# A change to a kernel

A Trainium2 kernel in raw Bass. Each change is traced through the code before it is run; then its result is given, and at the end why.

## The inputs

From the reference program:

~~~python
D_MODEL = 1024
BATCH = 1
SEQ = 256
DEPTH = 2
HEAD_DIM = 64
ROPE_THETA = 10000.0
EPS = 1e-6
Q_BLOCK = 128
A_HEADS = 4
MOBA_BLOCK = 256
MOBA_TOPK = 3
B_HEADS = 8
B_KV_HEADS = 2
WINDOW = 128
C_HEADS = 4
C_HALF = HEAD_DIM // 2
N_BRANCH = 3
D_FF = 2816
CONV_W = 3
A_W = A_HEADS * HEAD_DIM
B_QW = B_HEADS * HEAD_DIM
B_KVW = B_KV_HEADS * HEAD_DIM
C_W = C_HEADS * HEAD_DIM
IN_SIZES = (A_W, A_W, A_W, B_QW, B_KVW, B_KVW, C_W, C_W, C_W, N_BRANCH * D_MODEL)
IN_COLS = sum(IN_SIZES)
SPLIT_POINTS = tuple(np.cumsum(IN_SIZES)[:-1].tolist())
RWKV_HEADS = 8
RWKV_HEAD_DIM = 64
RWKV_WIDTH = RWKV_HEADS * RWKV_HEAD_DIM
DECAY_LORA = 64
AAA_LORA = 64
GATE_LORA = 128
RWKV_GN_EPS = 64e-5
RWKV_COLS = 3 * RWKV_WIDTH + DECAY_LORA + AAA_LORA + GATE_LORA
CONF_WIDTH = 256
CONF_CONV_WIDTH = 31
CONF_COLS = 2 * CONF_WIDTH
SHORT_WIDTH = 256
SHORT_CONV_WIDTH = 3
SHORT_COLS = 3 * SHORT_WIDTH
N_BRANCHES = 3
GATE_COLS = N_BRANCHES * D_MODEL
N_EXPERTS = 8
TOP_K = 2
def setup_inputs(seed=0):
    out = dict(first_inputs(seed))
    for name, value in second_inputs(seed + 1).items():
        if name != "x":
            out[name + "_2"] = value
    return out
def setup_inputs(seed=0):
    import zlib
    import numpy as np
    out = dict(_drawn_inputs(seed))
    spreads = {}
    factors = {'qn_a': 7.883,
     'kn_a': 8.0,
     'qn_b': 8.0,
     'kn_b': 8.0,
     'sinks': 7.046,
     'qn_c': 3.396,
     'kn_c': 3.256,
     'subln': 3.274,
     'conv_b': 4.725,
     'rwkv_w2_2': 8.0,
     'rwkv_a0_2': 5.546,
     'rwkv_k_k_2': 43.535,
     'rwkv_k_a_2': 7.489,
     'rwkv_ln_g_2': 30.483,
     'rwkv_ln_b_2': 29.517,
     'conf_dw_b_2': 5.206,
     'conf_ln_g_2': 21.696,
     'conf_ln_b_2': 23.408}
    for name, (base, spread) in spreads.items():
        noise = np.random.default_rng([zlib.crc32(name.encode()), seed]).standard_normal(out[name].shape)
        drawn = base * np.exp(spread * noise) if base else spread * noise
        out[name] = __import__('jax').numpy.asarray(drawn.astype(out[name].dtype))
    for name, factor in factors.items():
        out[name] = (out[name] * factor).astype(out[name].dtype)
    return out
~~~

## The kernel

This version passes the check below. Parts that the changes do not touch are left out, as marked.

~~~python
from contextlib import ExitStack
import numpy as np
import concourse.bass as bass
from concourse import mybir
F32 = mybir.dt.float32
F32R = mybir.dt.float32r
ALU = mybir.AluOpType
ACT = mybir.ActivationFunctionType
AX = mybir.AxisListType
P = 128
SEQ = 256
TB = SEQ // P
D = 1024
KT = D // P
DEPTH = 2
FF = 2816
FJ = FF // 256
N_EXP = 8
MORE = 3
UNIT = 2048
HD = 64
# ... lines 22 to 36 left out
FFN = 3 * FJ
MIX2_0 = DEPTH * LAYER1
FFN_0 = MIX2_0 + MIX2
MIX2_1 = FFN_0 + FFN
MOE_0 = MIX2_1 + MIX2
N_UNITS = MOE_0 + N_EXP * FFN
# ... lines 43 to 48 stand in the diff
    order = []
    for j in range(FJ):
# ... lines 51 to 66 left out
        self.at = [i % early if i < turnover else (i - turnover) % late for i in range(FFN)]
# ... lines 68 to 71 left out
    def last_user(self, i):
        b = self.at[i % FFN]
        return next(u for u in range(i - 1, i - 1 - FFN, -1) if self.at[u % FFN] == b)
# ... lines 75 to 84 left out
HOME = homes()
MOE_SLOT = Rotation(MOE_RING, MOE_RING_LATE, MOE_TURNOVER)
MOE_PART = Rotation(MOE_SPLIT, MOE_SPLIT_LATE, MOE_SPLIT_TURNOVER)
# ... lines 88 to 90 left out
        self.at, self.size = {}, 0
    def add(self, name, width):
        self.at[name] = (self.size, width)
# ... lines 94 to 112 left out
PAR = param_names()
# ... lines 114 to 116 left out
        self.sem, self.known, self.where = sem, known, where
        self.now, self.steps, self.kind, self.start = 0, {}, "once", 0
    def done(self, *key):
        key = self._named(key)
        self.now += 1
        self.steps[key] = (self.kind, self.now - self.start)
        return self.sem, 1
    def _value(self, kind, n, lag=0):
        if kind == "once":
            return n
        base, per = self.known.get("base", 1), self.known.get("per", 1)
# ... lines 128 to 132 left out
    def of(self, *key):
        last = self._named(key)
        key = last if last in self.steps or last in self.known else key
        return self.sem, self._value(*(self.steps.get(key) or self.known.get(key, ("once", 1))))
    def before(self, *key):
        return self.sem, self._value(*self.known.get(key, ("turn", 1)), lag=1)
    def last(self):
        return self.sem, self._value(self.kind, self.now - self.start)
    def same(self, key, as_key):
        self.steps[self._named(key)] = self.steps[self._named(as_key)]
    def enter(self):
        self.kind, self.start = "turn", self.now
# ... lines 145 to 149 left out
        self.kind, self.start = "after", self.now
        self.where["turn"], self.where["last"] = self.where["turns"], True
def emit(nc, known, stream, par_d, cst_d, rows_d, x_d, out_d, n_stages):
    turn_rows_d = nc.dram_tensor("turn_rows", (SEQ, D), F32).ap()
    slot_rows_d = nc.dram_tensor("slot_rows", (N_EXP - 1 + MORE + 1, P, D), F32).ap()
    ctx = ExitStack()
    with ctx:
        def sb(name, width):
            return ctx.enter_context(nc.sbuf_tensor(name, [P, -(-width // 8) * 8], F32))[:, 0:width]
        where = {"turn": None, "turns": None, "last": False}
        def steps(name):
            return Steps(ctx.enter_context(nc.semaphore(name)), known.get(name, {}), where)
# ... lines 162 to 167 stand in the diff
        group_rows = sb("group_rows", 2 * 512)
        xres = sb("xres", TB * D)
# ... lines 170 to 177 left out
        Z = sb("Z", 21504)
        z_at = nc.sbuf_base - 4 * 21504
        def rounded(name, at, width, base=None):
            return nc.alloc_sbuf_tensor_at(name, [P, width], F32R, offset=(z_at if base is None else base) + 4 * at)[:, :]
# ... lines 182 to 233 left out
        banks = [ctx.enter_context(nc.psum_tensor(f"bank{i}", [P, 512], F32))[:, :] for i in range(8)]
# ... lines 235 to 237 left out
        def ct(name, i=0, n=None):
            a, w = CST.at[name]
            return cst[:, a + i:a + (w if n is None else i + n)]
        small_at = {}
        def sm(name, width):
            if name not in small_at:
                used = sum(w for _, w in small_at.values())
                assert used + width <= 512
                small_at[name] = (used, width)
            a, w = small_at[name]
            return small[:, a:a + w]
        s_swapped = [ctx.enter_context(nc.semaphore(f"halves_swapped{b}")) for b in range(2)]
        T = steps("matmul_done")
        A = steps("scalar_done")
# ... lines 252 to 257 stand in the diff
        s_x = [ctx.enter_context(nc.semaphore(f"x{tb}_loaded")) for tb in range(TB)]
        s_norm_rows = ctx.enter_context(nc.semaphore("norm_rows_loaded"))
        s_group_rows = ctx.enter_context(nc.semaphore("group_rows_loaded"))
# ... lines 261 to 279 left out
        def moe_slot(i):
            b = MOE_SLOT.at[i]
            return home(b) if b < RING else (yT, xT)[b - RING]
# ... lines 283 to 300 left out
        def ffn_tile(kind, j):
# ... lines 302 to 307 stand in the diff
        for h in range(4):
# ... lines 309 to 414 left out
        xr = xres.rearrange("p (b n) -> p b n", b=TB)
# ... lines 416 to 423 left out
        y_hi, y_lo = rounded("y_hi", 1024, D, gates_at), rounded("y_lo", 1024 + D, D, gates_at)
        pick = gates[:, 3072:3328].rearrange("p (b n) -> p b n", b=TB)
        pickw = gates[:, 3328:3584].rearrange("p (b n) -> p b n", b=TB)
        pickT = rounded("pickT", 3584, TB * P, gates_at)
        pickw_sum = gates[:, 3840:4096]
# ... lines 429 to 431 left out
        def slot_table(name):
            a, w = slot_tables[name]
            return sm("gsum", 16)[:, 0:w] if name == "slot_share" else gates[:, 5120 + a:5120 + a + w]
        slot_rows = [[gates[:, 5120:5120 + D], Z[:, 12288:12288 + D]], [gates[:, a:a + D] for a in (1024, 1024 + D)]]
        xe_hi, xe_lo = (rounded(n, a, KT * P).rearrange("p (k n) -> p k n", k=KT)
                        for n, a in (("xe_hi", 13440), ("xe_lo", 14464)))
        hT_hi, hT_lo = (rounded(n, a, 512).rearrange("p (b n) -> p b n", b=2) for n, a in (("hT_hi", 15488), ("hT_lo", 16000)))
# ... lines 439 to 445 stand in the diff
        conf = Z[:, 3584:4608].rearrange("p (t n) -> p t n", n=SEQ)
# ... lines 447 to 461 left out
        stmp = Z[:, 20992:21504]
# ... lines 463 to 476 left out
        def grow(v, shape, axis):
            return v.unsqueeze(axis).broadcast_to(shape)
# ... lines 479 to 482 left out
        def _(sp):
# ... lines 484 to 519 left out
            if n_stages == 4:
                def load(i, expert):
                    sp.dma_start(moe_slot(i), stream[expert * FFN + (MOE_0 + i)]).then_inc(s_moe_slot[MOE_SLOT.at[i]], 16)
# ... lines 523 to 527 left out
                def turn(n, peeled, expert, next_expert=None):
# ... lines 529 to 535 stand in the diff
                        else:
                            sp.wait_ge(*V.before("moe_lo", user % FFN))
# ... lines 538 to 562 stand in the diff
            if n_stages >= 3:
                sp.wait_ge(*G.of("final"))
            sp.wait_ge(s_out, 32)
        @block.tensor
        def _(pe):
# ... lines 568 to 575 left out
                    t = nc.tensor.transpose(turn_bank(k)[:, at:at + P], src[:, tb, k * P:(k + 1) * P], ct("ident"))
# ... lines 577 to 747 left out
                                r = nc.tensor.transpose(banks[7][:, at], wide_norms[:, at], ct("ident"))
# ... lines 749 to 752 left out
                            r = nc.tensor.transpose(banks[3][:, tb * P:(tb + 1) * P], vb_rows[:, tb * P:(tb + 1) * P], ct("ident"))
# ... lines 754 to 1078 left out
            if n_stages == 4:
                mixer(1, MIX2_1)
                sel = sm("tables", 6 * 24).rearrange("p (t c) -> p t c", t=6)[:, 0:2, :]
# ... lines 1082 to 1087 left out
                for k in range(KT):
                    for tb in range(TB):
                        r = mm(banks[2 + k // 4][:, (k % 4) * P:(k % 4 + 1) * P], xr[:, tb, k * P:(k + 1) * P],
                               pick[:, tb, :], start=(tb == 0), stop=(tb == TB - 1))
                    if k % 4 == 3:
# ... lines 1093 to 1101 stand in the diff
                        i = MOE_UNIT[(kind, j)]
                        if i >= 2:
                            pe.wait_ge(*V.of("moe_lo", i))
                        else:
                            pe.wait_ge(*(V.of("first_lo", i) if peeled else V.before("moe_lo", i)))
                        for q in range(4):
                            k = q + 4 * (kind == "far")
# ... lines 1109 to 1116 stand in the diff
                            pe.wait_ge(*V.of("hT", j - 1))
                        for c in range(2):
# ... lines 1119 to 1130 stand in the diff
                        for c, half in order:
# ... lines 1132 to 1141 left out
                    for j in range(FJ):
                        if j == 0:
                            pe.wait_ge(*(V.of("xe0", 0) if peeled else V.before("xe", 0)))
                        elif j >= 2:
                            pe.wait_ge(*V.of("moe_hidden", j - 2))
                        up("near", j)
# ... lines 1148 to 1162 stand in the diff
                                r = mm(banks[7][:, 256:257], pick[:, tb, :], ct("token", tb, 1), start=(tb == 0), stop=(tb == TB - 1))
# ... lines 1164 to 1169 stand in the diff
                            if k % 4 == 3:
# ... lines 1171 to 1188 left out
        def _(sc):
# ... lines 1190 to 1611 left out
            if n_stages == 4:
# ... lines 1613 to 1625 left out
                def turn(n, peeled, last=False):
                    where["turn"] = n
                    order = moe_order()
                    def hT(j):
                        sc.wait_ge(*T.of("turned_hidden", j))
                        if j >= 2:
                            sc.wait_ge(*T.of("moe_down", j - 2))
# ... lines 1633 to 1638 stand in the diff
                            act_(y_rows[:, half:half + 1], ct("ones", 0, 1), ACT.Copy).then_inc(*A.done("y", half))
                        else:
                            sc.wait_ge(*T.before("moe_down", FJ - 1))
                            act_(y_rows[:, at], banks[half], ACT.Copy).then_inc(*A.done("y", half))
                    for i in range(2, FFN + 2):
                        at = i % FFN
                        if i < FFN or not last:
                            sc.wait_ge(*(moe_loaded(i, n) if i < FFN else moe_loaded(i - FFN, n + 1)))
                            user = MOE_PART.last_user(i)
# ... lines 1648 to 1653 left out
                        if kind == "far":
                            sc.wait_ge(*T.of("moe_far", j))
                            if j >= 2:
                                sc.wait_ge(*V.of("moe_hidden", j - 2))
# ... lines 1658 to 1676 stand in the diff
                load_turns(sc)
                with sc.Fori(1, where["turns"]) as n:
                    turn(n, False)
# ... lines 1680 to 1685 stand in the diff
                for tb in range(TB):
                    layer_norm_sum("ln2", 1, tb)
        @block.vector
        def _(ve):
            where["last"] = False
            v = nc.vector
            def own():
                ve.wait_ge(*V.last())
# ... lines 1694 to 2173 left out
                v.tensor_tensor(flat(a_), flat(kk), flat(t2), ALU.mult).then_inc(*V.done("at", l))
# ... lines 2175 to 2300 left out
                        v.tensor_tensor(invs[0][:, hs, :], other, grow(ct("near"), [P, 4, 64], 1), ALU.mult)\
# ... lines 2302 to 2374 left out
                            v.tensor_tensor(stmp, flat(state), banks[3], ALU.add).then_inc(*V.done("stmp", l, c))
# ... lines 2376 to 2433 left out
            if n_stages == 4:
# ... lines 2435 to 2473 left out
                v.tensor_tensor(wgt[:, :, 0:8], wv, grow(sm("wsum", 2), [P, TB, 8], 2), ALU.mult)\
                    .then_inc(*V.done("weights"))
# ... lines 2476 to 2487 stand in the diff
                one_hot(pick, 0, "sel", "pick0")
                first_split(1)
                def xe_low(ready, key):
                    for i in range(2):
# ... lines 2492 to 2526 stand in the diff
                                           in1=y_hi[:, at].bitcast(F32), op0=ALU.mult, op1=ALU.subtract).then_inc(*key)
# ... lines 2528 to 2544 stand in the diff
                        ve.wait_ge(*L.last())
                        v.tensor_tensor(row, row, over, ALU.add).then_inc(*L.done("slot_row"))
# ... lines 2547 to 2564 left out
                def add_slot_rows(tb, step):
# ... lines 2566 to 2568 left out
                    if step == 0:
                        ve.wait_ge(*A.of("scaled_rows", tb))
                        v.scalar_tensor_tensor(out=first, in0=first, scalar=share[:, tb:tb + 1], in1=xr[:, tb, :],
                                               op0=ALU.mult, op1=ALU.add).then_inc(*L.done("slots_added", tb))
                    else:
# ... lines 2574 to 2582 stand in the diff
                            .then_inc(*V.done("hT", j))
                    for i in range(2, FFN + 2):
                        at = i % FFN
                        if i < FFN or not last:
                            ve.wait_ge(*A.of("moe_hi", at))
                            v.tensor_tensor(moe_part(w_lo, at), moe_slot(at), moe_part(w_hi, at).bitcast(F32), ALU.subtract)\
                                .then_inc(*V.done("moe_lo", at))
                        kind, j = order[i - 2]
                        if kind == "far":
                            ve.wait_ge(*A.of("moe_silu", j))
                            if j >= 2:
                                ve.wait_ge(*T.of("turned_hidden", j - 2))
                            elif not peeled:
# ... lines 2596 to 2616 stand in the diff
                            if not last:
                                xe_low("xe", "xe")
                            hT(FJ - 1)
# ... lines 2620 to 2623 left out
                with ve.Fori(1, where["turns"]) as n:
# ... lines 2625 to 2637 stand in the diff
                layer_norm("ln2", 1, "x2", lambda tb, half: T.of("last_scattered", tb, half), add_last, by_half=True)
            V.steps[("final",)] = (V.kind, V.now - V.start)
        @block.gpsimd
        def _(po):
            where["last"] = False
            g = nc.gpsimd
            def own():
                po.wait_ge(*G.last())
# ... lines 2646 to 2730 left out
            if n_stages == 4:
# ... lines 2732 to 2760 left out
                for tb in range(TB):
                    for k in range(2):
# ... lines 2763 to 2765 left out
                        g.indirect_dma_start(slot_rows[tb][k], None, slots_d, bass.IndirectOffsetOnAxis(ap=at, axis=0))\
# ... lines 2767 to 2773 stand in the diff
    i, j = np.meshgrid(np.arange(P), np.arange(P), indexing="ij")
    c["ident"] = (i == j).astype(f)
# ... lines 2776 to 2779 left out
        half = dim // 2
# ... lines 2781 to 2788 left out
    same = i // CHUNK == j // CHUNK
# ... lines 2790 to 2825 left out
    stream, par = np.empty((N_UNITS, P, UNIT), np.float32), {}
    at = [0]
# ... lines 2828 to 2832 left out
        for kind, j in ffn_order():
# ... lines 2834 to 2836 left out
        for kind, j in moe_order():
# ... lines 2838 to 2851 left out
        two = lambda n: np.tile(x[n][l], 2).reshape(P, 1)
# ... lines 2853 to 2881 left out
    rows = np.stack([np.concatenate([x[n][l] for n in ("ln1_g_2", "ln1_b_2", "ln2_g_2", "ln2_b_2", "rwkv_ln_g_2",
                                                       "rwkv_ln_b_2")]) for l in range(DEPTH)])
# ... lines 2884 to 2899 left out
~~~

## The check

Each version is built for the chip and then run in the instruction-level simulator with its race detector on. The run must end, and the outputs must be finite and agree with the reference within bounds. A version can fail by a data race, a semaphore race, a deadlock, NaN or inf, wrong values, a read of memory that it has not written, or a refusal by the build. The simulator fills memory that was never written with NaN and refuses most reads of bytes that still belong to an earlier tile.

## Change 1, to the kernel above

~~~diff
--- before.py
+++ after.py
@@ -43,6 +43,9 @@
 RING = 4
 MOE_RING, MOE_RING_LATE, MOE_TURNOVER = 6, 5, 18
 MOE_SPLIT, MOE_SPLIT_LATE, MOE_SPLIT_TURNOVER = 4, 3, 24
+TAIL = P // 4
+TURNS = N_EXP + MORE
+TAIL_COLUMN = N_EXP + TURNS
 SLOTS_ADDED = [("near", 7), ("down", 5), ("down", 7), ("down", 9)]
 SPLIT = 3
 def ffn_order():
@@ -162,6 +165,7 @@
         ring = sb("ring", RING * UNIT)
         ring_at = nc.sbuf_base - 4 * RING * UNIT
         par = sb("par", PAR.size)
+        par_at = nc.sbuf_base - 4 * (-(-PAR.size // 8) * 8)
         cst = sb("cst", CST.size)
         norm_rows = sb("norm_rows", 2 * D)
         norm_rows_at = nc.sbuf_base - 4 * 2 * D
@@ -252,6 +256,8 @@
         V = steps("vector_done")
         G = steps("pool_done")
         L = steps("last_turn_rows_found")
+        TQ = steps("tail_rows_gathered")
+        AQ = steps("tail_rows_rounded")
         s_head = ctx.enter_context(nc.semaphore("head_loaded"))
         s_const = ctx.enter_context(nc.semaphore("const_loaded"))
         s_par = ctx.enter_context(nc.semaphore("par_loaded"))
@@ -302,6 +308,11 @@
             return summed(kind) if wide(kind, j) else banks[2 if kind == "gate" else 6]
         def cols3(i):
             return slice(i * P, (i + 1) * P)
+        def scattered(tb, half):
+            return banks[4 + 2 * tb + half]
+        def tail_tile(i):
+            return slice(i * TAIL, (i + 1) * TAIL)
+        tail_up, tail_y, turned_tail, tail_pickT = banks[2][:, 0:P], banks[3][:, 0:SEQ], banks[7][:, 0:P], banks[5][:, SEQ:2 * SEQ]
         QK_TILES = {0: 0, 1: 1, 2: 2, 3: 3, 6: 4, 7: 5, 8: 6, 9: 7, 10: 8, 12: 9, 13: 10, 14: 11, 15: 12}
         QK_PAIRS = [(0, 2), (2, 2), (4, 2), (6, 2), (8, 1), (9, 2), (11, 2)]
         JOBS = []
@@ -439,7 +450,17 @@
         turn_rows = Z[:, 12288:12288 + D]
         row_at_and_back = ctx.enter_context(nc.sbuf_tensor("row_at", [P, 8], mybir.dt.uint32))
         row_at, rows_back_at = row_at_and_back[:, 0:1], row_at_and_back[:, 1:1 + 2 * TB]
-        turn_cells = ctx.enter_context(nc.sbuf_tensor("turn_cells", [1, 2 + MORE], mybir.dt.int32))[:, :]
+        turn_cells = ctx.enter_context(nc.sbuf_tensor("turn_cells", [1, 16], mybir.dt.int32))[:, :]
+        xq = par[:, 0:KT * TAIL]
+        yq_hi, yq_lo = (rounded(n, a, SEQ, par_at) for n, a in (("yq_hi", 256), ("yq_lo", 512)))
+        pick_q = par[:, 768:768 + TB * TAIL].rearrange("p (b n) -> p b n", b=TB)
+        quarter = par[:, 832:836]
+        act_q = par[:, 896:896 + P].rearrange("p (b n) -> p b n", b=2)
+        hTq = par[:, 1024:1024 + P].rearrange("p (b n) -> p b n", b=2)
+        hid_q = par[:, 1152:1152 + 2 * P].rearrange("p (b n) -> p b n", b=2)
+        pickw_q = par[:, 1408:1408 + TB * P].rearrange("p (b n) -> p b n", b=TB)
+        pickwq_sum = par[:, 1664:1664 + TB * P]
+        pickTq = rounded("pickTq", 1920, 4 * TB * P, par_at).rearrange("p (q n) -> p q n", q=4)
         rkv = Z[:, 0:3584].rearrange("p (t n) -> p t n", n=SEQ)
         r_, k_, v_ = rkv[:, 0:4, :], rkv[:, 4:8, :], rkv[:, 8:12, :]
         wa, pg = rkv[:, 12, :], rkv[:, 13, :]
@@ -529,7 +550,9 @@
                     where["turn"] = n
                     for i in range(2, FFN if next_expert is None else FFN + 2):
                         user = MOE_SLOT.last_user(i)
-                        if user >= 2:
+                        if next_expert is None and user >= 0:
+                            sp.wait_ge(*T.of("moe_unit", user))
+                        elif user >= 2:
                             sp.wait_ge(*V.of("moe_lo", user))
                         elif peeled:
                             sp.wait_ge(*(V.of("first_lo", user) if user >= 0 else first_free(i)))
@@ -538,25 +561,23 @@
                         if i < FFN:
                             load(i, expert)
                         else:
+                            if i == FFN and peeled:
+                                next_expert = next_expert()
                             load(i - FFN, next_expert)
-                def further(n):
-                    return sp.value_load(turn_cells[0:1, bass.ds(n - (N_EXP - 1), 1)], min_val=0, max_val=N_EXP - 1)
+                def expert_of(n):
+                    return sp.value_load(turn_cells[0:1, bass.ds(n, 1)], min_val=0, max_val=N_EXP - 1)
+                def second_expert():
+                    sp.wait_ge(*V.of("turns"))
+                    return sp.value_load(turn_cells[0:1, 1:2], min_val=0, max_val=N_EXP - 1)
                 for i in range(2):
                     sp.wait_ge(*first_free(i))
                     load(i, 0)
-                turn(0, True, 0, 1)
-                with sp.Fori(1, N_EXP - 1) as n:
-                    turn(n, False, n, n + 1)
+                turn(0, True, 0, second_expert)
                 load_turns(sp)
-                turn(N_EXP - 1, False, N_EXP - 1)
-                first_further = sp.value_load(turn_cells[0:1, 1:2], min_val=0, max_val=N_EXP - 1)
-                with sp.If(N_EXP - 1 < where["turns"]):
-                    for i in range(FFN, FFN + 2):
-                        sp.wait_ge(*V.of("moe_lo", MOE_SLOT.last_user(i)))
-                        load(i - FFN, first_further)
-                    with sp.Fori(N_EXP, where["turns"] + 1) as n:
-                        turn(n, False, further(n), further(n + 1))
+                with sp.Fori(1, where["turns"]) as n:
+                    turn(n, False, expert_of(n), expert_of(n + 1))
                 where["last"] = True
+                turn(where["turns"], False, expert_of(where["turns"]))
             for tb in range(TB):
                 sp.wait_ge(*(V.of("x2", 1, tb) if n_stages == 4 else V.of("final")))
                 sp.dma_start(out_rows[:, tb, :], xr[:, tb, :]).then_inc(s_out, 16)
@@ -1093,9 +1114,20 @@
                         r.then_inc(*T.done("gather0", k // 4))
                 def scatter(tb, half):
                     for y in (y_hi, y_lo):
-                        r = mm(banks[2 + 4 * tb + half], pickT[:, tb * P:(tb + 1) * P], y[:, half * 512:(half + 1) * 512],
-                               start=(y is y_hi), stop=(y is y_lo))
+                        mm(scattered(tb, half), pickT[:, tb * P:(tb + 1) * P], y[:, half * 512:(half + 1) * 512],
+                           start=(y is y_hi), stop=False)
+                    for q in range(2):
+                        for y in (yq_hi, yq_lo):
+                            r = mm(scattered(tb, half)[:, q * SEQ:(q + 1) * SEQ], pickTq[:, 2 * half + q, tb * P:(tb + 1) * P], y,
+                                   start=False, stop=(q == 1 and y is yq_lo))
                     return r
+                def gather_tail():
+                    pe.wait_ge(*L.of("pick_q"))
+                    for k in range(KT):
+                        for tb in range(TB):
+                            r = mm(banks[3][:, k * TAIL:(k + 1) * TAIL], xr[:, tb, k * P:(k + 1) * P], pick_q[:, tb, :],
+                                   start=(tb == 0), stop=(tb == TB - 1))
+                    r.then_inc(*TQ.done("gathered"))
                 def turn(n, peeled, last=False):
                     where["turn"] = n
                     def up(kind, j):
@@ -1109,8 +1141,34 @@
                             for a, b in ((xe_hi, w_hi), (xe_lo, w_hi), (xe_hi, w_lo)):
                                 r = mm(banks[4 + j % 2], a[:, k, :], moe_part(b, i)[:, q * 512:(q + 1) * 512],
                                        start=(k == 0 and a is xe_hi and b is w_hi), stop=(k == KT - 1 and b is w_lo))
+                        if last:
+                            r = up_tail(kind, j, i)
                         r.then_inc(*T.done("moe_unit", i))
                         T.same((f"moe_{kind}", j), ("moe_unit", i))
+                    def up_tail(kind, j, i):
+                        if kind == "near" and j:
+                            pe.wait_ge(*V.of("tail_hidden", j - 1))
+                        for q in range(4):
+                            k = q + 4 * (kind == "far")
+                            w = moe_slot(i)[:, q * 512:(q + 1) * 512].rearrange("p (g f n) -> p g f n", g=2, f=4)
+                            for f in range(4):
+                                r = mm(tail_up[tail_tile(f), :].rearrange("p (g n) -> p g n", g=2),
+                                       xq[:, k * TAIL:(k + 1) * TAIL], w[:, :, f, :], start=(k == 0), stop=(k == KT - 1))
+                        return r
+                    def turn_tail(j):
+                        pe.wait_ge(*V.of("tail_hidden", j))
+                        if j:
+                            pe.wait_ge(*A.of("hTq", j - 1))
+                        nc.tensor.transpose(turned_tail, hid_q[:, j % 2, :], ct("ident")).then_inc(*T.done("turned_tail", j))
+                    def down_tail(j, i):
+                        pe.wait_ge(*A.of("hTq", j))
+                        for c in range(2):
+                            for f in range(4):
+                                r = mm(tail_y[tail_tile(f), :], hTq[:, j % 2, tail_tile(c)],
+                                       moe_slot(i)[:, c * D + f * SEQ:c * D + (f + 1) * SEQ],
+                                       start=(j == 0 and c == 0), stop=(j == FJ - 1 and c == 1))
+                        if j == FJ - 1:
+                            r.then_inc(*T.done("tail_y"))
                     def turn_hidden(j):
                         pe.wait_ge(*V.of("moe_hidden", j))
                         if j:
@@ -1119,12 +1177,16 @@
                             r = nc.tensor.transpose(banks[6][:, c * P:(c + 1) * P], hid_m[:, j % 2, c * P:(c + 1) * P],
                                                     ct("ident"))
                         r.then_inc(*T.done("turned_hidden", j))
+                        if last:
+                            turn_tail(j)
                     def down(j):
                         i = MOE_UNIT[("down", j)]
                         pe.wait_ge(*V.of("moe_lo", i))
                         pe.wait_ge(*V.of("hT", j))
                         if j == 0:
                             pe.wait_ge(*A.of("y", 1))
+                        if last:
+                            down_tail(j, i)
                         order = [(c, half) for c in range(2) for half in range(2)]
                         if last and j == FJ - 1:
                             order = [(c, half) for half in range(2) for c in range(2)]
@@ -1148,15 +1210,18 @@
                         if j == 0:
                             pe.wait_ge(*(V.of("xe0", 1) if peeled else V.before("xe", 1)))
                         up("far", j)
+                        if j == FJ - 1 and last:
+                            pe.wait_ge(*V.of("moe_hidden", j - 1))
+                            for tb in range(TB):
+                                nc.tensor.transpose(banks[5][:, tb * P:(tb + 1) * P], pickw[:, tb, :], ct("ident"))
+                                r = nc.tensor.transpose(tail_pickT[:, tb * P:(tb + 1) * P], pickw_q[:, tb, :], ct("ident"))
+                            r.then_inc(*T.done("pickT"))
                         if j:
                             turn_hidden(j - 1)
                         if j >= 2:
                             down(j - 2)
-                        if j == 8 and last:
-                            pe.wait_ge(*V.of("pickw"))
-                            for tb in range(TB):
-                                r = nc.tensor.transpose(banks[7][:, tb * P:(tb + 1) * P], pickw[:, tb, :], ct("ident"))
-                            r.then_inc(*T.done("pickT"))
+                        if j == 8 and peeled:
+                            gather_tail()
                         if j == 4 and not last:
                             pe.wait_ge(*V.of("pick"))
                             for tb in range(TB):
@@ -1164,6 +1229,8 @@
                             r.then_inc(*T.done("row_at"))
                     if not last:
                         pe.wait_ge(s_gathered, n * 16 + 16)
+                        if peeled:
+                            pe.wait_ge(*AQ.of("xq"))
                         for k in range(KT):
                             r = nc.tensor.transpose(banks[2 + k // 4][:, (k % 4) * P:(k % 4 + 1) * P],
                                                     turn_rows[:, k * P:(k + 1) * P], ct("ident"))
@@ -1633,6 +1700,18 @@
                         elif not peeled:
                             sc.wait_ge(*T.before("moe_down", FJ - 1))
                         act_(hT_hi[:, j % 2, :], banks[6][:, 0:256], ACT.Copy).then_inc(*A.done("hT", j))
+                    def silu_tail(j):
+                        if j >= 2:
+                            sc.wait_ge(*V.of("tail_hidden", j - 2))
+                        act_(act_q[:, j % 2, :], tail_up[:, 0:64], ACT.Silu).then_inc(*A.done("tail_silu", j))
+                    def turned_tail_out(j):
+                        sc.wait_ge(*T.of("turned_tail", j))
+                        if j >= 2:
+                            sc.wait_ge(*T.of("moe_down", j - 2))
+                        turned = turned_tail.rearrange("p (c g n) -> p c g n", c=2, g=2)
+                        for g in range(2):
+                            act_(hTq[64 * g:64 * g + 64, j % 2, :].rearrange("p (c n) -> p c n", c=2), turned[64 * g:64 * g + 64, :, g, :],
+                                 ACT.Copy).then_inc(*A.done("hTq", j))
                     for half in range(2):
                         at = slice(half * 512, (half + 1) * 512)
                         if peeled:
@@ -1658,19 +1737,30 @@
                             elif not peeled:
                                 sc.wait_ge(*V.before("moe_hidden", FJ - 1))
                             act_(act_m[:, j % 2, :], banks[4 + j % 2][:, 0:256], ACT.Silu).then_inc(*A.done("moe_silu", j))
+                            if last:
+                                silu_tail(j)
                             if j:
                                 hT(j - 1)
+                                if last:
+                                    turned_tail_out(j - 1)
+                            if peeled and j == 9:
+                                sc.wait_ge(*TQ.of("gathered"))
+                                act_(xq, banks[3][:, 0:KT * TAIL], ACT.Copy).then_inc(*AQ.done("xq"))
                             if last and j in (1, 2):
                                 act_(xr[:, j - 1, :], xr[:, j - 1, :], ACT.Copy, scale=ALPHA).then_inc(*A.done("scaled_rows", j - 1))
-                            if j == 9 and last:
+                            if j == FJ - 1 and last:
                                 sc.wait_ge(*T.of("pickT"))
-                                act_(pickw_sum, banks[7][:, 0:256], ACT.Copy, accum_out=sm("slot_weight", 1))\
+                                act_(pickw_sum, banks[5][:, 0:256], ACT.Copy, accum_out=sm("slot_weight", 1))\
+                                    .then_inc(*A.done("slot_weight"))
+                                act_(pickwq_sum, tail_pickT, ACT.Copy, accum_out=sm("tail_weight", 1))\
                                     .then_inc(*A.done("slot_weight"))
                         if (kind, j) == ("down", FJ - 3):
                             for x in range(0 if last else 2):
                                 sc.wait_ge(*T.of("gather", x))
                                 act_(flat(xe_hi[:, 4 * x:4 * x + 4, :]), banks[2 + x], ACT.Copy).then_inc(*A.done("xe", x))
                             hT(FJ - 1)
+                            if last:
+                                turned_tail_out(FJ - 1)
                 A.enter()
                 turn(0, True)
                 A.again()
@@ -1680,6 +1770,8 @@
                 A.leave()
                 turn(where["turns"], False, True)
                 sc.wait_ge(*L.of("res2", 1, 1))
+                sc.wait_ge(*T.of("tail_y"))
+                act_(yq_hi, tail_y, ACT.Copy, scale=sm("tail_weight", 1)).then_inc(*A.done("last_yq"))
                 for half in range(2):
                     sc.wait_ge(*T.of("last_half", half))
                     y_high(half, A.done("last_y", half))
@@ -2476,12 +2568,12 @@
                 ve.wait_ge(*T.of("places"))
                 v.tensor_copy(place[:, :, 0:8], banks[1][:, 0:16].rearrange("p (b e) -> p b e", b=TB))\
                     .then_inc(*V.done("place"))
-                v.tensor_scalar(sm("full", 8), banks[1][:, 16:24], P + 0.5, None, ALU.is_gt).then_inc(*V.done("full"))
+                v.tensor_copy(sm("count", 8), banks[1][:, 16:24]).then_inc(*V.done("count"))
                 own()
                 def one_hot(dst, n, times, key):
                     for tb in range(TB):
                         which = tables[:, 0:48] if times == "sel" else tables[:, 96:144]
-                        at = bass.ds(n + 24 * tb, 1)
+                        at = bass.ds(n + (24 * tb + (0 if key == "pick0" else N_EXP)), 1)
                         v.tensor_scalar(dst[:, tb, :], ct("slots"), tables[:, 48:96][:, at], which[:, at],
                                         ALU.is_equal, ALU.mult).then_inc(*V.done(key))
                 ve.wait_ge(*V.of("place"))
@@ -2492,35 +2584,66 @@
                         ve.wait_ge(*A.of(ready, i))
                         v.tensor_tensor(flat(xe_lo[:, 4 * i:4 * i + 4, :]), banks[2 + i],
                                         flat(xe_hi[:, 4 * i:4 * i + 4, :]).bitcast(F32), ALU.subtract).then_inc(*V.done(key, i))
-                v.tensor_tensor_scan(sm("nth", 8), ct("ones", 0, 8), sm("full", 8), 0.0, ALU.mult, ALU.add)\
+                count, biggest, runs, over_cap = sm("count", 8), sm("biggest", 8), sm("runs", 8), sm("full", 8)
+                turn_of, more_of, cap = sm("turn_of", 8), sm("more_of", 8), sm("cap", 8)
+                rows = TURNS + 1
+                mine, further = (par[:, a:a + 8 * rows].rearrange("p (q e) -> p q e", q=rows) for a in (1024, 1120))
+                which = par[:, 1216:1216 + 8 * rows].rearrange("p (q e) -> p q e", q=rows)
+                shift, whom = par[:, 1312:1312 + rows], par[:, 1328:1328 + rows]
+                theirs = par[:, 2048:2048 + 8 * 6 * rows].rearrange("p (q t e) -> p q t e", q=rows, t=6)
+                v.memset(biggest, 0.0).then_inc(*V.done("biggest"))
+                v.memset(runs, 0.0).then_inc(*V.done("biggest"))
+                v.tensor_reduce(sm("most", 1), count[:, 1:8], AX.X, ALU.max).then_inc(*V.done("biggest"))
+                own()
+                v.tensor_scalar(biggest[:, 1:8], count[:, 1:8], sm("most", 1), None, ALU.is_equal).then_inc(*V.done("biggest"))
+                own()
+                v.tensor_tensor_scan(runs, ct("ones", 0, 8), biggest, 0.0, ALU.mult, ALU.add).then_inc(*V.done("biggest"))
+                own()
+                v.scalar_tensor_tensor(out=biggest, in0=runs, scalar=1.0, in1=biggest, op0=ALU.is_equal, op1=ALU.mult)\
+                    .then_inc(*V.done("biggest"))
+                own()
+                v.tensor_scalar(cap, biggest, float(TAIL), float(P), ALU.mult, ALU.add).then_inc(*V.done("cap"))
+                own()
+                v.tensor_tensor(over_cap, count, cap, ALU.is_gt).then_inc(*V.done("full"))
+                v.scalar_tensor_tensor(out=turn_of, in0=runs, scalar=0.5, in1=ct("slots", 0, 8), op0=ALU.is_gt, op1=ALU.subtract)\
+                    .then_inc(*V.done("turn_of"))
+                own()
+                v.tensor_tensor_scan(sm("nth", 8), ct("ones", 0, 8), over_cap, 0.0, ALU.mult, ALU.add)\
                     .then_inc(*V.done("nth"))
-                own()
-                v.tensor_scalar(turn_cells[:, 0:1], sm("nth", 8)[0:1, 7:8], float(N_EXP - 1), None, ALU.add)\
-                    .then_inc(*V.done("cells"))
-                v.tensor_scalar(turn_cells[:, 1 + MORE:2 + MORE], sm("nth", 8)[0:1, 7:8], 0.0, None, ALU.mult)\
-                    .then_inc(*V.done("cells"))
-                mine = sm("mine", 8 * MORE).rearrange("p (q e) -> p q e", q=MORE)
-                which = sm("which", 8 * MORE).rearrange("p (q e) -> p q e", q=MORE)
-                theirs = stmp[:, 0:8 * 6 * MORE].rearrange("p (q t e) -> p q t e", q=MORE, t=6)
-                for q in range(MORE):
-                    v.scalar_tensor_tensor(out=mine[:, q, :], in0=sm("nth", 8), scalar=q + 1.0, in1=sm("full", 8),
-                                           op0=ALU.is_equal, op1=ALU.mult).then_inc(*V.done("mine"))
-                own()
-                v.tensor_tensor(which, mine, grow(ct("slots", 0, 8), [P, MORE, 8], 1), ALU.mult).then_inc(*V.done("which"))
-                for q in range(MORE):
-                    v.tensor_tensor(theirs[:, q, :, :], grow(mine[:, q, :], [P, 6, 8], 1), every[:, :, 0:8], ALU.mult)\
-                        .then_inc(*V.done("theirs"))
-                own()
-                v.tensor_reduce(sm("whom", MORE), which, AX.X, ALU.add).then_inc(*V.done("whom"))
-                for q in range(MORE):
-                    v.tensor_reduce(every[:, :, 8 + q:9 + q].rearrange("p t c -> p (t c)"), theirs[:, q, :, :], AX.X, ALU.add)\
-                        .then_inc(*V.done("column"))
-                own()
-                v.tensor_copy(turn_cells[:, 1:1 + MORE], sm("whom", MORE)[0:1, :]).then_inc(*V.done("cells"))
-                v.tensor_scalar(place[:, :, 8:8 + MORE], place[:, :, 8:8 + MORE], -float(P), None, ALU.add)\
-                    .then_inc(*V.done("cells"))
+                v.tensor_tensor(turn_of, biggest, turn_of, ALU.subtract).then_inc(*V.done("turn_of"))
+                own()
+                v.tensor_scalar(sm("last_turn", 1), sm("nth", 8)[:, 7:8], float(N_EXP - 1), None, ALU.add).then_inc(*V.done("last_turn"))
+                v.scalar_tensor_tensor(out=more_of, in0=sm("nth", 8), scalar=float(N_EXP - 1), in1=over_cap, op0=ALU.add, op1=ALU.mult)\
+                    .then_inc(*V.done("more_of"))
+                xe_low("xe0", "xe0")
+                own()
+                v.tensor_copy(turn_cells[:, 0:1], sm("last_turn", 1)[0:1, :]).then_inc(*V.done("cells"))
+                v.scalar_tensor_tensor(out=turn_of, in0=biggest, scalar=sm("last_turn", 1), in1=turn_of, op0=ALU.mult, op1=ALU.max)\
+                    .then_inc(*V.done("turn_of"))
+                v.tensor_tensor(further[:, 0:TURNS, :], grow(more_of, [P, TURNS, 8], 1), grow(ct("slots", 1, TURNS), [P, TURNS, 8], 2),
+                                ALU.is_equal).then_inc(*V.done("further"))
+                own()
+                v.tensor_tensor(mine[:, 0:TURNS, :], grow(turn_of, [P, TURNS, 8], 1), grow(ct("slots", 0, TURNS), [P, TURNS, 8], 2),
+                                ALU.is_equal).then_inc(*V.done("mine"))
+                v.tensor_copy(mine[:, TURNS, :], biggest).then_inc(*V.done("mine"))
+                own()
+                v.tensor_tensor(mine[:, 0:TURNS, :], mine[:, 0:TURNS, :], further[:, 0:TURNS, :], ALU.add).then_inc(*V.done("mine"))
+                v.tensor_tensor(further[:, 0:TURNS, :], further[:, 0:TURNS, :], grow(cap, [P, TURNS, 8], 1), ALU.mult).then_inc(*V.done("further"))
+                v.tensor_scalar(further[:, TURNS, :], biggest, float(P), None, ALU.mult).then_inc(*V.done("further"))
+                own()
+                v.tensor_tensor(which, mine, grow(ct("slots", 0, 8), [P, rows, 8], 1), ALU.mult).then_inc(*V.done("which"))
+                v.tensor_reduce(shift, further, AX.X, ALU.add).then_inc(*V.done("shift"))
+                v.tensor_tensor(theirs, grow(mine, [P, rows, 6, 8], 2), grow(every[:, :, 0:8], [P, rows, 6, 8], 1), ALU.mult)\
+                    .then_inc(*V.done("theirs"))
+                own()
+                v.tensor_reduce(whom, which, AX.X, ALU.add).then_inc(*V.done("whom"))
+                v.tensor_reduce(every[:, :, N_EXP:N_EXP + rows].rearrange("p t c -> p c t"), theirs, AX.X, ALU.add)\
+                    .then_inc(*V.done("column"))
+                own()
+                v.tensor_copy(turn_cells[:, 1:TURNS], whom[0:1, 1:TURNS]).then_inc(*V.done("cells"))
+                v.tensor_tensor(place[:, :, N_EXP:N_EXP + rows], place[:, :, N_EXP:N_EXP + rows], grow(shift, [P, TB, rows], 1),
+                                ALU.subtract).then_inc(*V.done("cells"))
                 V.same(("turns",), ("cells",))
-                xe_low("xe0", "xe0")
                 def y_low(half, key):
                     at = slice(half * 512, (half + 1) * 512)
                     v.scalar_tensor_tensor(out=y_lo[:, at], in0=banks[half], scalar=sm("slot_weight", 1),
@@ -2528,17 +2651,18 @@
                 def find_slot_rows(part):
                     row, over, hot = (slot_table(n).rearrange("p (b e) -> p b e", b=TB) for n in ("slot_row", "slot_over", "slot_hot"))
                     rank = sm("rank", 16).rearrange("p (b e) -> p b e", b=TB)
-                    experts = ct("slots", 0, 8)
                     if part == 0:
-                        v.tensor_scalar(slot_table("slot_first"), experts, float(P), None, ALU.mult).then_inc(*L.done("slot_first"))
-                        v.tensor_scalar(slot_table("slot_more"), experts, -float(P), float(P * (N_EXP - 2)), ALU.mult, ALU.add)\
+                        v.tensor_scalar(slot_table("slot_first"), sm("turn_of", 8), float(P), None, ALU.mult).then_inc(*L.done("slot_first"))
+                        v.tensor_scalar(slot_table("slot_more"), sm("nth", 8), float(P), float(P * (N_EXP - 2)), ALU.mult, ALU.add)\
                             .then_inc(*L.done("slot_more"))
-                        v.tensor_scalar(over, place[:, :, 0:8], P - 0.5, None, ALU.is_gt).then_inc(*L.done("slot_over"))
+                        v.tensor_tensor(over, place[:, :, 0:8], grow(sm("cap", 8), [P, TB, 8], 1), ALU.is_ge).then_inc(*L.done("slot_over"))
                         v.tensor_scalar(slot_table("slot_end"), sm("nth", 8)[:, 7:8], float(P), P * (N_EXP - 1) - 0.5, ALU.mult, ALU.add)\
                             .then_inc(*L.done("slot_end"))
                         ve.wait_ge(*L.last())
-                        v.scalar_tensor_tensor(out=slot_table("slot_more"), in0=sm("nth", 8), scalar=float(P), in1=slot_table("slot_more"),
-                                               op0=ALU.mult, op1=ALU.add).then_inc(*L.done("slot_more"))
+                        v.tensor_tensor(slot_table("slot_more"), slot_table("slot_more"), slot_table("slot_first"), ALU.subtract)\
+                            .then_inc(*L.done("slot_more"))
+                        ve.wait_ge(*L.last())
+                        v.tensor_tensor(slot_table("slot_more"), slot_table("slot_more"), sm("cap", 8), ALU.subtract).then_inc(*L.done("slot_more"))
                         v.tensor_tensor(row, place[:, :, 0:8], grow(slot_table("slot_first"), [P, TB, 8], 1), ALU.add).then_inc(*L.done("slot_row"))
                         ve.wait_ge(*L.last())
                         v.tensor_tensor(over, over, grow(slot_table("slot_more"), [P, TB, 8], 1), ALU.mult).then_inc(*L.done("slot_over"))
@@ -2574,9 +2698,26 @@
                         ve.wait_ge(*L.of("slots_added", tb))
                         v.scalar_tensor_tensor(out=xr[:, tb, :], in0=second, scalar=share[:, TB + tb:TB + tb + 1], in1=first,
                                                op0=ALU.mult, op1=ALU.add).then_inc(*L.done("res2", 1, tb))
+                def pick_tail():
+                    for tb in range(TB):
+                        v.tensor_scalar(pick_q[:, tb, :], ct("slots", 0, TAIL), place[:, tb, TAIL_COLUMN:TAIL_COLUMN + 1],
+                                        sel[:, tb, TAIL_COLUMN:TAIL_COLUMN + 1], ALU.is_equal, ALU.mult).then_inc(*L.done("pick_q"))
+                    v.tensor_reduce(quarter, ct("ident").rearrange("p (q n) -> p q n", q=4), AX.X, ALU.add).then_inc(*L.done("quarter"))
+                def weigh_tail():
+                    for tb in range(TB):
+                        v.tensor_scalar(pickw_q[:, tb, :].rearrange("p (h n) -> p h n", h=4), grow(ct("slots", 0, TAIL), [P, 4, TAIL], 1),
+                                        place[:, tb, TAIL_COLUMN:TAIL_COLUMN + 1], wgt[:, tb, TAIL_COLUMN:TAIL_COLUMN + 1],
+                                        ALU.is_equal, ALU.mult).then_inc(*V.done("pickw"))
                 def turn(n, peeled, last=False):
                     where["turn"] = n
                     order = moe_order()
+                    def hidden_tail(j):
+                        ve.wait_ge(*A.of("tail_silu", j))
+                        if j >= 2:
+                            ve.wait_ge(*T.of("turned_tail", j - 2))
+                        v.tensor_tensor(hid_q[:, j % 2, :].rearrange("p (g n) -> p g n", g=2), grow(act_q[:, j % 2, :], [P, 2, 64], 1),
+                                        grow(tail_up[:, 64:P], [P, 2, 64], 1), ALU.mult)\
+                            .then_inc(*V.done("tail_hidden", j))
                     def hT(j):
                         ve.wait_ge(*A.of("hT", j))
                         v.tensor_tensor(hT_lo[:, j % 2, :], banks[6][:, 0:256], hT_hi[:, j % 2, :].bitcast(F32), ALU.subtract)\
@@ -2596,21 +2737,29 @@
                                 ve.wait_ge(*T.before("turned_hidden", FJ - 1))
                             v.tensor_tensor(hid_m[:, j % 2, :], act_m[:, j % 2, :], banks[4 + j % 2][:, 256:512], ALU.mult)\
                                 .then_inc(*V.done("moe_hidden", j))
+                            if last:
+                                hidden_tail(j)
                         if kind == "far" and j:
                             hT(j - 1)
+                            if peeled and j == 7:
+                                pick_tail()
                             if peeled and 3 <= j < 7:
                                 find_slot_rows(j - 3)
                             if j == 7 and last:
                                 one_hot(pickw, n, "wgt", "pickw")
+                                weigh_tail()
                             if j == 2 and not last:
                                 ve.wait_ge(*(T.of("gather0", 1) if peeled else T.before("gather", 1)))
                                 one_hot(pick, n + 1, "sel", "pick")
                             if j == 5 and not last:
                                 ve.wait_ge(*T.of("row_at"))
                                 v.tensor_copy(row_at, banks[7][:, 256:257]).then_inc(*V.done("row_at"))
-                            if j == 9 and last:
+                            if j == FJ - 1 and last:
                                 ve.wait_ge(*A.of("slot_weight"))
-                                v.tensor_scalar(pickT, banks[7][:, 0:256], 0.0, None, ALU.is_gt).then_inc(*V.done("pickT"))
+                                v.tensor_scalar(pickT, banks[5][:, 0:256], 0.0, None, ALU.is_gt).then_inc(*V.done("pickT"))
+                                for q in range(4):
+                                    v.tensor_scalar(pickTq[:, q, :], tail_pickT, 0.0, quarter[:, q:q + 1], ALU.is_gt, ALU.mult)\
+                                        .then_inc(*V.done("pickT"))
                         if last and (kind, j) in SLOTS_ADDED:
                             add_slot_rows(*divmod(SLOTS_ADDED.index((kind, j)), 2))
                         if (kind, j) == ("down", FJ - 3):
@@ -2625,13 +2774,16 @@
                     turn(n, False)
                 V.leave()
                 turn(where["turns"], False, True)
+                ve.wait_ge(*A.of("last_yq"))
+                v.scalar_tensor_tensor(out=yq_lo, in0=tail_y, scalar=sm("tail_weight", 1), in1=yq_hi.bitcast(F32),
+                                       op0=ALU.mult, op1=ALU.subtract).then_inc(*V.done("last_yq"))
                 for half in range(2):
                     ve.wait_ge(*A.of("last_y", half))
                     y_low(half, V.done("last_y", half))
                 own()
                 def add_last(tb, half, total):
                     d = xr[:, tb, half * 512:(half + 1) * 512]
-                    return v.scalar_tensor_tensor(out=d, in0=banks[2 + 4 * tb + half], scalar=1.0, in1=d, op0=ALU.mult,
+                    return v.scalar_tensor_tensor(out=d, in0=scattered(tb, half), scalar=1.0, in1=d, op0=ALU.mult,
                                                   op1=ALU.add, accum_out=total)
                 for tb in range(TB):
                     ve.wait_ge(*L.of("res2", 1, tb))
@@ -2767,7 +2919,8 @@
                             .then_inc(s_slots_back[2 * tb + k], 16)
                 ln("ln2", 1, "x2")
             G.steps[("final",)] = (G.kind, G.now - G.start)
-    return {"matmul_done": T.steps, "scalar_done": A.steps, "vector_done": V.steps, "pool_done": G.steps, "last_turn_rows_found": L.steps}
+    return {"matmul_done": T.steps, "scalar_done": A.steps, "vector_done": V.steps, "pool_done": G.steps, "last_turn_rows_found": L.steps,
+            "tail_rows_gathered": TQ.steps, "tail_rows_rounded": AQ.steps}
 def constants():
     f = np.float32
     c = {}
~~~

### Trace

1. Hunks in order.
- Constants: `TAIL` = 32, `TURNS` = 11, `TAIL_COLUMN` = 19; `par_at`; semaphores `TQ`, `AQ`.
- PSUM: `scattered` = banks 4..7; `tail_up` = bank 2 [0:128], `tail_y` = bank 3 [0:256], `turned_tail` = bank 7 [0:128], `tail_pickT` = bank 5 [256:512].
- SBUF: `turn_cells` [1,16]; `xq`, `yq_hi/lo`, `pick_q`, `quarter`, `act_q`, `hTq`, `hid_q`, `pickw_q`, `pickwq_sum`, `pickTq` laid over `par` [0:2944].
- SP: expert read from `turn_cells`, a loop, then a last turn that waits on `moe_unit`.
- PE: `scatter` with tail terms, `gather_tail`, `up_tail`, `turn_tail`, `down_tail`; `pickT` transposes move to bank 5 at j = 10.
- ScalarE: `silu_tail`, `turned_tail_out`, `xq` copy, `tail_weight`, `yq_hi`.
- VectorE: new routing tables, `find_slot_rows`, `pick_tail`, `weigh_tail`, `hidden_tail`, `pickTq`, `yq_lo`, `add_last`.

2. Raw slots read by PE in the last turn. `up_tail` and `down_tail` read `moe_slot(i)`. Can SP overwrite a slot early? With `next_expert is None and user >= 0`, SP waits `T.of("moe_unit", user)`. In `up` that increment sits on the `up_tail` result. In `down`, `down_tail` is issued before the main matmuls, and the Trainium skill, "PSUM — Partial Sum Buffer", says matmuls start and complete in program order. The key of the down increment is in lines left out. The load itself is covered through `V.of("moe_lo", i)`, which follows `moe_hi` and `moe_loaded`. No overwrite shows.

3. `turn_cells`. Cell 0 is the last turn number, 7 + nth. Cells 1..10 are `whom[1:11]`. The largest index read is `expert_of(n + 1)` = `turns` ≤ 10 while at most `MORE` = 3 experts overflow. `second_expert` waits `V.of("turns")`, the last `cells` step. Every cell read is written.

4. Bank 3 in the peeled turn. `gather_tail` (j = 8) writes bank 3 [0:256] after `L.of("pick_q")`. Earlier readers of bank 3 are the `xe0` copy and `xe_low("xe0")`; PE waited `V.of("xe0", 1)` at j = 0. ScalarE copies to `xq` after `TQ.of("gathered")`, and the end-of-turn transposes into banks 2 and 3 wait `AQ.of("xq")`. Each k's group is opened and closed (tb 0, 1) before the next `start`, so the cleared bits harm no open sum. Later reads of `xq` follow the same `AQ` wait on PE. Ordered on both sides.

5. Bank 2, `tail_up`. `up_tail` near j writes partitions 32f..32f+31, one quadrant per f, with `start` at k = 0, so the four groups stay independent. The output is [32, 2, 64] and `w[:, :, f, :]` is [128, 2, 64]. `silu_tail(j)` reads after `moe_far` j. `hidden_tail(j)` reads after `tail_silu` j. Near j+1 waits `tail_hidden` j. Near 0 follows `V.before("xe", 0)` for bank 2. The three engines alternate.

6. Bank 7, `turned_tail`. `turn_tail(j)` waits `tail_hidden` j and `A.of("hTq", j - 1)`. The key `("hTq", j)` is set twice, and the second value is waited on. The copy for g = 0 carries its own increment, so count n+2 implies both. `hTq` slot reuse waits `moe_down` j−2. `hid_q` holds the 64 hidden columns twice, so after the transpose row g·64+n, column (c, g, t) is hidden feature c·128+g·64+n of token t. The contraction in `down_tail` matches rows c·128+p of the down weight.

7. Bank 5 at j = 10. `up("far", 10)` uses bank 4; bank 5 held j = 9. PE waits `V.of("moe_hidden", 9)` before transposing into bank 5. The removed wait was `V.of("pickw")`. `pickw` and `pickw_q` are written at far 7 with increments on V, and `moe_hidden` 9 is a later count of the same semaphore, so that wait covers them. ScalarE reads bank 5 after `T.of("pickT")`. VectorE reads after the second `slot_weight` step. Serial.

8. `par` overlays. `mine` [1024:1120], `further` [1120:1216], `which` [1216:1312], `shift`, `whom` [1312:1340] and `theirs` [2048:2624] live only before the turns. `hTq`, `hid_q` and `pickTq` reuse those bytes in the last turn, after long chains through T and V. `PAR.size` is left out; 2944 columns are needed. Whether `par` is still read late is also in lines left out. `pick_tail` reads `place` and `sel` column 19, written by the `column` and `cells` steps on VectorE with no `own()` in `pick_tail`. The wait just before it, `A.of("hT", 6)`, chains through PE's `V.of("moe_hidden", 6)`, a later V count. Column 19 lies inside the 24 of `tables`.

9. Same-engine pairs in the routing block. `memset(runs)`, then `own()`, then the scan: ordered. `turn_of` is written, then `own()`, rewritten from `biggest`, then `own()` after `xe_low`, then the max. `further` is written, `own()`, then read and scaled. In that group the add into `mine` reads `further[:, 0:TURNS, :]` and the next instruction writes `further` in place, with no wait between them: a write after a read on one strict-FIFO queue, streaming the same addresses in the same order. The measured hazard in the Trainium skill, "VectorE: DVE Perf Modes", is read-after-write; for this pair it does not say. A detector report is possible here.

10. Routing values. Take biggest = 3, no overflow. `runs` is 1 from e = 3, so `turn_of` = biggest − (runs>0.5) + e = 0,1,2,3,3,4,5,6, and the max lifts e = 3 to 7. For `further`, row q compares `more_of` with `ct("slots", 1, TURNS)` = q+1, and `more_of` = 7 + nth, so the first overflow lands on turn 7, with biggest at 8. In `find_slot_rows` the overflow row is place − cap + 128·(nth+6), which is turn 7 for nth = 1. Consistent. `one_hot` column n + 8 matches `every[:, :, 8:20]`. `grow(shift, [P, TB, rows], 1)` has the right shape.

11. Last scatter. It now writes banks 4..7 and reads `yq_hi`, `yq_lo`, `pickTq`. The waits before it are left out. On VectorE `last_yq` and `pickT` precede `last_y` in count, so a wait on `last_y` covers `yq_lo`, `yq_hi` through `A.of("last_yq")`, and the readers of banks 4 and 5. Bank 6's last reader `hT(10)` and bank 7's `hTq` 10 are waited on in `down(10)`. The tail matmuls add with `start=False` onto columns whose bits the first full-width matmul set. `pickTq[:, q]` masks partitions to quarter q, matching `tail_y` partition group f = output columns f·256.

12. Legality. VectorE ops take one PSUM tensor input each. Tail outputs start at partitions 0/32/64/96. The fp32 `up_tail` and `down_tail` operands are both plain F32, and the scatter operands both F32R. Whether `mm` accepts a 3-D output at partition 96 depends on lines left out. On fp32 column tiles the Trainium skill does not say.

13. Weighing. No fault is certain on the printed lines. The possible ones, in order: a build refusal of the column-tiled matmuls or the `par` size, the unwaited `further` pair in step 9, and a gap in the unseen scatter waits. The riskiest new access is the bank 5 transposes at j = 10, closed by `pe.wait_ge(*V.of("moe_hidden", j - 1))`. The forecast is a pass, with moderate confidence.

Verdict before the run: it passes the check (chance of passing: 60 in 100).

### Result

The version passed the check. It also gave the right result on a Trainium2 chip.

## Why change 1 passed

A near version failed with a data race:

~~~text
PsumBankConflict: PSUM bank conflict (core 0): PE WRITE(bank4) and the earlier PE WRITE(bank4) both use PSUM bank 4, partitions 0-31, and nothing orders them: the earlier instruction is PE instruction #14536 and engine PE is only synchronized with PE instructions through #14526. PSUM collision: two Tensor Engine matmuls from different row tiles (stationary operands at SBUF partitions 0 and 32, tiling mode 32x128) write the same PSUM bank quadrant (partitions 0-127 and 0-127) without ordering. The PE array runs different row tiles of one tiling mode concurrently; on trn2 this is NRT error 1004 (PSUM_COLLISION) at 4 or more fp32 columns per matmul and silently wrong sums at 1-2 columns.
[cut]
~~~

From that version to this one:

~~~diff
--- before.py
+++ after.py
@@ -453,11 +453,13 @@
         turn_cells = ctx.enter_context(nc.sbuf_tensor("turn_cells", [1, 16], mybir.dt.int32))[:, :]
         xq = par[:, 0:KT * TAIL]
-        yq_hi, yq_lo = (rounded(n, a, SEQ, par_at) for n, a in (("yq_hi", 0), ("yq_lo", 512)))
-        act_q, hid_q = (par[:, a:a + w].rearrange("p (b n) -> p b n", b=2) for a, w in ((1024, P), (1280, 2 * P)))
-        hTq = par[:, 1536:1536 + P].rearrange("p (b n) -> p b n", b=2)
-        pick_q = par[:, 2048:2048 + TB * TAIL].rearrange("p (b n) -> p b n", b=TB)
-        pickw_q = par[:, 2176:2176 + TB * P].rearrange("p (b n) -> p b n", b=TB)
-        pickTq = rounded("pickTq", 2432, TB * P, par_at)
-        pickwq_sum = par[:, 2688:2688 + TB * P]
+        yq_hi, yq_lo = (rounded(n, a, SEQ, par_at) for n, a in (("yq_hi", 256), ("yq_lo", 512)))
+        pick_q = par[:, 768:768 + TB * TAIL].rearrange("p (b n) -> p b n", b=TB)
+        quarter = par[:, 832:836]
+        act_q = par[:, 896:896 + P].rearrange("p (b n) -> p b n", b=2)
+        hTq = par[:, 1024:1024 + P].rearrange("p (b n) -> p b n", b=2)
+        hid_q = par[:, 1152:1152 + 2 * P].rearrange("p (b n) -> p b n", b=2)
+        pickw_q = par[:, 1408:1408 + TB * P].rearrange("p (b n) -> p b n", b=TB)
+        pickwq_sum = par[:, 1664:1664 + TB * P]
+        pickTq = rounded("pickTq", 1920, 4 * TB * P, par_at).rearrange("p (q n) -> p q n", q=4)
         rkv = Z[:, 0:3584].rearrange("p (t n) -> p t n", n=SEQ)
         r_, k_, v_ = rkv[:, 0:4, :], rkv[:, 4:8, :], rkv[:, 8:12, :]
@@ -1116,8 +1118,7 @@
                            start=(y is y_hi), stop=False)
                     for q in range(2):
-                        rows = tail_tile(2 * half + q)
                         for y in (yq_hi, yq_lo):
-                            r = mm(scattered(tb, half)[:, q * SEQ:(q + 1) * SEQ], pickTq[rows, tb * P:(tb + 1) * P], y[rows, :],
-                                   start=False, stop=(y is yq_lo))
+                            r = mm(scattered(tb, half)[:, q * SEQ:(q + 1) * SEQ], pickTq[:, 2 * half + q, tb * P:(tb + 1) * P], y,
+                                   start=False, stop=(q == 1 and y is yq_lo))
                     return r
                 def gather_tail():
@@ -2702,4 +2703,5 @@
                         v.tensor_scalar(pick_q[:, tb, :], ct("slots", 0, TAIL), place[:, tb, TAIL_COLUMN:TAIL_COLUMN + 1],
                                         sel[:, tb, TAIL_COLUMN:TAIL_COLUMN + 1], ALU.is_equal, ALU.mult).then_inc(*L.done("pick_q"))
+                    v.tensor_reduce(quarter, ct("ident").rearrange("p (q n) -> p q n", q=4), AX.X, ALU.add).then_inc(*L.done("quarter"))
                 def weigh_tail():
                     for tb in range(TB):
@@ -2756,5 +2758,7 @@
                                 ve.wait_ge(*A.of("slot_weight"))
                                 v.tensor_scalar(pickT, banks[5][:, 0:256], 0.0, None, ALU.is_gt).then_inc(*V.done("pickT"))
-                                v.tensor_scalar(pickTq, tail_pickT, 0.0, None, ALU.is_gt).then_inc(*V.done("pickT"))
+                                for q in range(4):
+                                    v.tensor_scalar(pickTq[:, q, :], tail_pickT, 0.0, quarter[:, q:q + 1], ALU.is_gt, ALU.mult)\
+                                        .then_inc(*V.done("pickT"))
                         if last and (kind, j) in SLOTS_ADDED:
                             add_slot_rows(*divmod(SLOTS_ADDED.index((kind, j)), 2))
~~~

The fragile place is the tail part of `scatter`, where several matmuls add into one bank, `scattered(tb, half)`, which is bank 4 for tb 0, half 0.

The near version sliced its operands by `rows = tail_tile(2 * half + q)`. For half 0 that puts `pickTq[rows, ...]` and `y[rows, :]` at partitions 0 to 31 for q = 0 and 32 to 63 for q = 1. These are two 32-row tiles of the array, both writing all 128 partitions of bank 4, at columns 0:256 and 256:512. The message names that: "stationary operands at SBUF partitions 0 and 32, tiling mode 32x128". The part shown gives no source lines, but among the printed lines only those two q steps write bank 4 from 32-row operands at partitions 0 and 32.

The rule comes from the Trainium skill, "PSUM — Partial Sum Buffer", and the message agrees: different row tiles of one tiling mode may not write one bank quadrant at once, and software must order them.

This version passes `pickTq[:, 2 * half + q, tb * P:(tb + 1) * P]` and the whole `y`, so each matmul contracts over 128 partitions and no row tile exists. The selection moved into data: `quarter` sums `ident` in four groups of 32 columns, and multiplying by `quarter[:, q:q + 1]` zeroes the other 96 partitions of `pickTq[:, q, :]`. The chip run was right too.

The trace in hindsight. The pass was reached, but the deciding risk was not tested. Step 11 came closest: it saw `pickTq[:, q]` masked to quarter q and checked it only for values, not as what avoids row tiles sharing bank 4. Step 13 ranked the bank 5 transposes as riskiest instead.

The result settles these doubts for this run: the build accepts the column-tiled fp32 matmuls and the 2944 columns of `par`, the unwaited `further` pair of step 9 is not reported, and the scatter waits suffice. Steps 2, 8, 11 and 12 rested on left-out lines; step 11 guessed a wait on `last_y`.

To carry over. When a change adds matmuls that write one PSUM bank from operands sliced by partition, list each stationary operand's start partition and row count: different row tiles of one tiling mode into the same PSUM bank quadrant need ordering, while full 128-row operands masked with zeros avoid the tiles.
